# A change to a kernel

A Trainium2 kernel in raw Bass. Each change is traced through the code before it is run; then its result is given, and at the end why.

## The inputs

From the reference program:

~~~python
D_MODEL = 1024
BATCH = 1
SEQ = 256
DEPTH = 2
SSM_WIDTH = D_MODEL // 2
SSM_GROUP = 16
SSM_GROUPS = SSM_WIDTH // SSM_GROUP
SSM_STATE = 64
ATTN_WIDTH = D_MODEL - SSM_WIDTH
ATTN_HEAD_DIM = 64
ATTN_HEADS = ATTN_WIDTH // (2 * ATTN_HEAD_DIM)
IN_COLS = SSM_WIDTH + 3 * ATTN_WIDTH
D_FF = 2752
N_EXPERTS = 8
TOP_K = 2
D_FF_EXPERT = 3584
N_DENSE = (DEPTH + 1) // 2
N_MOE = DEPTH // 2
Q_BLOCK = 128
NORM_EPS = 1e-6
STEP_MIN = 1e-3
STEP_MAX = 1e-1
kernel_name = "hymba_style_s5_diffattn_moe_encoder"
~~~

The reference program's inputs, by name, type and shape:

~~~text
x: float32 [1, 256, 1024]
g_mix: float32 [2, 1024]
w_in: float32 [2, 1024, 2048]
ssm_lambda_re: float32 [2, 2, 32, 64]
ssm_lambda_im: float32 [2, 2, 32, 64]
ssm_log_step: float32 [2, 2, 32]
ssm_b_re: float32 [2, 2, 32, 64, 16]
ssm_b_im: float32 [2, 2, 32, 64, 16]
ssm_c_re: float32 [2, 2, 32, 16, 64]
ssm_c_im: float32 [2, 2, 32, 16, 64]
ssm_d: float32 [2, 512]
w_glu: float32 [2, 512, 512]
b_glu: float32 [2, 512]
g_ssm_out: float32 [2, 512]
lambda_q1: float32 [2, 64]
lambda_k1: float32 [2, 64]
lambda_q2: float32 [2, 64]
lambda_k2: float32 [2, 64]
g_subln: float32 [2, 128]
w_out: float32 [2, 1024, 1024]
g_ffn: float32 [2, 1024]
dense_w_gate: float32 [1, 1024, 2752]
dense_w_up: float32 [1, 1024, 2752]
dense_w_down: float32 [1, 2752, 1024]
w_router: float32 [1, 1024, 8]
b_router: float32 [1, 8]
moe_w_gate: float32 [1, 8, 1024, 3584]
moe_w_up: float32 [1, 8, 1024, 3584]
moe_w_down: float32 [1, 8, 3584, 1024]
g_final: float32 [1024]
~~~

## The kernel

This version passes the check below. Parts that the changes do not touch are left out, as marked.

~~~python
import math
from contextlib import ExitStack
import numpy as np
import concourse.bass as bass
from concourse import mybir
# ... lines 6 to 11 stand in the diff
D = 1024
KT = D // P
SEQ = 256
TT = SEQ // P
DEPTH = 2
SW = 512
FT = SW // P
GROUP, STATE = 16, 64
NG = SW // GROUP
GP = NG // 2
# ... lines 22 to 29 stand in the diff
INV2PI = 1.0 / (2.0 * math.pi)
# ... lines 31 to 34 left out
C_ID, C_ONE, C_TRI, C_DIST, C_T, C_SLOT, C_E8 = 0, 128, 256, 384, 896, 1152, 1280
# ... lines 36 to 42 stand in the diff
UL = len(UNITS)
FIRST = {}
# ... lines 45 to 50 stand in the diff
    who = UNITS[u % UL][1]
# ... lines 52 to 74 stand in the diff
            names = "abcd"[:len(shape)]
            sizes = dict(zip(names, shape))
# ... lines 77 to 87 left out
        S = part(0, 2, 2, 2)
        A = part(8, 2 * HEADS)
# ... lines 90 to 92 left out
        qT = sb("qT", [P, HEADS, SEQ])
        kT = sb("kT", [P, HEADS, SEQ])
        v = sb("v", [P, TT, 512])
        cat = sb("cat", [P, KT, SEQ])
        yt = sb("yt", [P, FT, SEQ])
# ... lines 98 to 128 stand in the diff
        def last_use(c):
            stage, k = [("zu", 1), ("zqkv", 1), ("zqkv", 3), ("zqkv", 5), ("glu", 1), ("out", 1), ("out", 3)][c % 7]
# ... lines 131 to 138 stand in the diff
            sp.dma_start(par[:], params).then_inc(s["in_par"], 16)
# ... lines 140 to 176 stand in the diff
            with sp.Fori(0, NE) as e:
# ... lines 178 to 187 stand in the diff
            sp.wait_ge(s["out_done"], 16)
        @block.gpsimd
# ... lines 190 to 199 stand in the diff
                    pool.wait_ge(s["scanned"], n + 1)
                    if n >= 2:
# ... lines 202 to 209 stand in the diff
            def link(ins):
                chain[0] += 1
                ins.then_inc(s["act_chain"], 1)
                act.wait_ge(s["act_chain"], chain[0])
            def full(u):
                act.wait_ge(s["unit_done"], u + 1)
            def norm_squares(m):
# ... lines 217 to 220 left out
                nc.scalar.activation(col[:, 8:10], col[:, 4:6], ACT.Sqrt).then_inc(s["small_act"], 1)
            def norm_empty(l, stage, gain):
                for k in (1, 3):
# ... lines 224 to 228 left out
                    ins.then_inc(s["emptied_act"], 1)
            def phases(l, i):
# ... lines 231 to 237 left out
                nc.scalar.activation(rnd[:], phase[:], ACT.Copy, bias=ROUND).then_inc(s["phase_ready"], 1)
            def trigs(l, i):
# ... lines 240 to 243 left out
                    act.wait_ge(s["rot2"], n - 1)
# ... lines 245 to 255 stand in the diff
                nc.scalar.activation(small[:, 3], small[:, 1], ACT.Exp)
                nc.scalar.activation(col[:, 12:14], col[:, 10:12], ACT.Exp).then_inc(s["small_act"], 1)
                act.wait_ge(s["small_dve"], 4 * l + 2)
                nc.scalar.activation(small[:, 5:7], small[:, 7:9], ACT.Sin, scale=-TWOPI).then_inc(s["small_act"], 1)
                if l == 0:
                    act.wait_ge(s["in_x"], 16)
                else:
                    act.wait_ge(s["dense_added"], 1)
                norm_squares(2 * l)
                norm_empty(l, "norm", Q_GMIX)
                for k in range(2):
                    u = unit(l, "zu", k)
                    full(u)
                    nc.scalar.activation(uT[:, 2 * k:2 * k + 2, :], ps[:, bank(u)].rearrange("p (a t) -> p a t", a=2),
                                         ACT.Copy).then_inc(s["emptied_act"], 1)
# ... lines 271 to 306 left out
                for h in range(HEADS):
                    u = unit(l, "at", h)
                    full(u)
                    nc.scalar.activation(AT[:, h], ps[:, bank(u)].rearrange("p (k t) -> p k t", k=TT),
                                         ACT.Copy).then_inc(s["emptied_act"], 1)
                for k in range(2):
# ... lines 313 to 316 left out
                    nc.scalar.activation(osq[:, k], pb, ACT.Square).then_inc(s["emptied_act"], 1)
                for k in range(2):
                    u = unit(l, "oss", k)
                    full(u)
                    nc.scalar.activation(sd[:, k], ps[:, bank(u)], ACT.Sqrt, bias=col[:, 18:19],
                                         scale=1.0 / (2 * HD)).then_inc(s["emptied_act"], 1)
                u = unit(l, "gss")
                full(u)
# ... lines 325 to 370 stand in the diff
        @block.vector
        def _(dve):
            chain = [0]
            def link(ins):
                chain[0] += 1
                ins.then_inc(s["dve_chain"], 1)
                dve.wait_ge(s["dve_chain"], chain[0])
            def full(u):
                dve.wait_ge(s["unit_done"], u + 1)
            ts, tt, stt = nc.vector.tensor_scalar, nc.vector.tensor_tensor, nc.vector.scalar_tensor_tensor
# ... lines 381 to 387 left out
            def norm_scale(m):
                dve.wait_ge(s["sumsq"], m + 1)
                ts(col[:, 4:6], col[:, 0:4:2], 1.0 / D, EPS, ALU.mult, ALU.add).then_inc(s["rstd"], 2)
# ... lines 391 to 498 left out
            def score(l, k):
# ... lines 500 to 506 left out
                stt(Sk, dist, -SLOPES[h], ps[:, bank(u)].rearrange("p (a t) -> p a t", a=TT),
                    ALU.mult, ALU.add).then_inc(s["emptied_dve"], 1)
                dve.wait_ge(s["emptied_dve"], emptied(u)[1])
                c = 64 + 4 * (h % 2) + 2 * m
                link(nc.vector.reduce_max(col[:, 34:36], Sk, axis=AX.X))
                ts(col[:, c:c + 2], col[:, 34:36], -1.0, None, ALU.mult).then_inc(s["score_ready"], 1)
            def attend(l, h):
# ... lines 514 to 522 left out
                for q in range(TT):
# ... lines 524 to 529 stand in the diff
                    dve.wait_ge(s["in_x"], 16)
# ... lines 531 to 542 left out
                for k in range(2):
                    who, n = emptied(unit(l, "glu", k))
                    dve.wait_ge(s["emptied_act"], n)
# ... lines 546 to 556 left out
                for k in range(2):
                    dve.wait_ge(s["emptied_act"], emptied(unit(l, "oss", k))[1])
# ... lines 559 to 562 left out
                dve.wait_ge(s["emptied_act"], emptied(unit(l, "gss"))[1])
# ... lines 564 to 568 left out
                for k in range(4):
                    u = unit(l, "out", k)
# ... lines 571 to 602 stand in the diff
            def wide(c):
                return col[:, c:c + TT].rearrange("p (a b) -> p a b", b=1).to_broadcast([P, TT, NE])
# ... lines 605 to 616 left out
            tt(col[:, 40:42], col[:, 52:54], col[:, 50:52], ALU.subtract).then_inc(s["routed_exp"], 1)
            tt(sel, oh0, oh1, ALU.add).then_inc(s["sel_ready"], 1)
            dve.wait_ge(s["ex_done"], 1)
# ... lines 620 to 625 left out
            dve.wait_ge(s["pos_done"], 1)
# ... lines 627 to 629 left out
            link(ts(rt[:, 7], rt[:, 6], -1.0 - CAP, None, ALU.add))
# ... lines 631 to 669 stand in the diff
            mm = nc.tensor.matmul
            def free(u):
                if u >= RINGN:
                    who, n = emptied(u - RINGN)
                    pe.wait_ge(s["emptied_act" if who == "A" else "emptied_dve"], n)
            def empty_wait(u):
                who, n = emptied(u)
                pe.wait_ge(s["emptied_act" if who == "A" else "emptied_dve"], n)
            def norm(l, stage, m):
                pe.wait_ge(s["hn_ready"], m + 1)
# ... lines 680 to 711 left out
            def outputs(l, i):
# ... lines 713 to 725 left out
                ins.then_inc(s["c_done"], 1)
            def zqkv(l, k):
                u = unit(l, "zqkv", k)
                if k % 2 == 0:
                    mix_wait(pe, chunk(l, 1 + k // 2))
                if k < 4:
                    project(l, u, chunk(l, 1 + k // 2), k % 2)
                else:
                    free(u)
                    t = k - 4
                    for f in range(KT):
# ... lines 737 to 781 stand in the diff
                norm(l, "norm", 2 * l)
                ht_ready(l, "norm")
                mix_wait(pe, chunk(l, 0))
                for k in range(2):
                    project(l, unit(l, "zu", k), chunk(l, 0), k)
                empty_wait(unit(l, "zu", 1))
                pe.wait_ge(s["in_b"], 16 * (l + 1))
# ... lines 789 to 798 left out
                pe.wait_ge(s["g_ready"], FT * (l + 1))
# ... lines 800 to 859 left out
                    ins.then_inc(s["unit_done"], 1)
# ... lines 861 to 867 stand in the diff
                    ins = mm(ps[:, 4, t * NE:(t + 1) * NE], hT[:, f, t * P:(t + 1) * P], wr[:, f, :],
                             start=(f == 0), stop=(f == KT - 1))
            ins.then_inc(s["lg_done"], 1)
            pe.wait_ge(s["sel_ready"], 1)
            tri = cst[:, C_TRI:C_TRI + P]
            mm(ps[:, 5, 0:NE], tri, rt[:, 4, 0], start=True, stop=True)
            mm(ps[:, 5, NE:2 * NE], ones, rt[:, 4, 0], start=True, stop=False)
# ... lines 875 to 915 stand in the diff
    p = np.arange(P)
# ... lines 917 to 925 left out
def kernel(**inputs):
# ... lines 927 to 934 left out
    def on_all(r):
        return np.broadcast_to(r[:, None, :], (r.shape[0], P, r.shape[1]))
    step = np.broadcast_to(a["ssm_log_step"][..., None], a["ssm_lambda_re"].shape)
    par = np.concatenate([
        by_feature(a["g_mix"], KT), by_feature(a["g_ffn"], KT), by_feature(a["ssm_d"], FT),
        by_feature(a["b_glu"], FT), by_feature(a["g_ssm_out"], FT), by_feature(a["g_subln"], 1),
        by_state(a["ssm_lambda_re"]), by_state(a["ssm_lambda_im"]), by_state(step),
        on_all(np.concatenate([a["lambda_q1"], a["lambda_k1"], a["lambda_q2"], a["lambda_k2"]], 1)),
        on_all(np.broadcast_to(a["b_router"], (DEPTH, NE)))], 2)
    rows = on_all(np.concatenate([a["g_final"], a["g_ffn"][1]])[None])[0]
    bmat = np.zeros((DEPTH, 4, 2, GROUP, FT, 2, 2, 2, STATE), f32)
    cmat = np.zeros((DEPTH, 2, STATE, 2, FT, 4, 2, 2, GROUP), f32)
    for r, (b, c) in enumerate((("ssm_b_re", "ssm_c_re"), ("ssm_b_im", "ssm_c_im"))):
        b6 = a[b].reshape(DEPTH, 2, FT, 4, 2, STATE, GROUP)
# ... lines 949 to 952 left out
    bmat = bmat.reshape(DEPTH, P, FT, 2, 2, P)
    cmat = cmat.reshape(DEPTH, P, 2, ST, 32)
    def chunks(w, kt, n):
        return w.reshape(DEPTH, kt, P, n, 512).transpose(0, 3, 2, 1, 4)
# ... lines 957 to 978 stand in the diff
    aps = [nc.dram_tensor(k, v.shape, F32, kind="ExternalInput").ap() for k, v in arrays.items()]
# ... lines 980 to 983 left out
~~~

## The check

Each version is built for the chip and then run in the instruction-level simulator with its race detector on. The run must end, and the outputs must be finite and agree with the reference within bounds. A version can fail by a data race, a semaphore race, a deadlock, NaN or inf, wrong values, a read of memory that it has not written, or a refusal by the build. The simulator fills memory that was never written with NaN and refuses most reads of bytes that still belong to an earlier tile. The race detector takes semaphore waits and drains, with what follows from them, as order. Queue order serves between TensorE's matmuls and transposes, except in the row-tile case below; on another engine it does not order a compute instruction's write after an earlier compute instruction's read, whatever the distance. It also counts as data races, when nothing orders them, two engines on one PSUM bank and 32-partition quadrant, reads included; two matmuls from different row tiles of one tiling mode into one bank and quadrant; and two Pool instructions in which different Q7 cores both read or both write the same 16 partitions, the cores being counted from each operand's start partition. A wait on an engine's compute instruction covers its earlier compute instructions. Most reads of SBUF or PSUM bytes last written under another tensor's name are refused, padding included.

## Change 1, to the kernel above

~~~diff
--- before.py
+++ after.py
@@ -6,6 +6,7 @@
 ALU = mybir.AluOpType
 ACT = mybir.ActivationFunctionType
 F32 = mybir.dt.float32
+F32R = mybir.dt.float32r
 I32 = mybir.dt.int32
 AX = mybir.AxisListType
 P = 128
@@ -22,8 +23,13 @@
 ST = GP * 2
 HEADS, HD = 4, 64
 DFF, DFF_E, NE = 2752, 3584, 8
-NF_D = -(-DFF // P)
-NF_E = DFF_E // P
+HC = 2 * P
+NC_D = -(-DFF // HC)
+NC_E = DFF_E // HC
+PIECE = 4 * 2 * HC
+RING = 6
+AHEAD = 4
+SKIP = 3
 CAP = P
 EPS = 1e-6
 ROUND = 1.5 * 2.0 ** 23
@@ -36,7 +42,6 @@
 C_N = 1296
 Q_GMIX, Q_GFFN, Q_D, Q_BGLU, Q_GSSM, Q_GSUB, Q_LRE, Q_LIM, Q_LS, Q_LQ, Q_BR = 0, 8, 16, 20, 24, 28, 29, 61, 93, 125, 381
 Q_N = Q_BR + NE
-R_GF, R_GM = 0, D
 UNITS = ([("norm", "D"), ("norm", "A")] * 2 + [("zu", "A")] * 2 + [("zqkv", "A")] * 6 + [("glu", "A")] * 2
          + [("scores", "D")] * 8 + [("at", "A")] * 4 + [("ot", "A")] * 2 + [("oss", "A")] * 2
          + [("gss", "A")] + [("out", "D")] * 4 + [("fnorm", "D"), ("fnorm", "A")] * 2)
@@ -45,6 +50,7 @@
 for _i, (_s, _) in enumerate(UNITS):
     FIRST.setdefault(_s, _i)
 RING0, RINGN = 4, 4
+SCATTER = (4, 5, 7, 4)
 def unit(l, stage, k=0):
     return l * UL + FIRST[stage] + k
 def emptied(u):
@@ -52,23 +58,42 @@
     return who, (u // UL) * sum(w == who for _, w in UNITS) + sum(w == who for _, w in UNITS[:u % UL + 1])
 def bank(u):
     return RING0 + u % RINGN
-def encoder(nc, x, consts, rows, params, bmat, cmat, wmix, wglu, wrouter, wdense, wmoe, out):
+def pieces_before(m):
+    return 3 * NC_D + 3 * NC_E * m
+def encoder(nc, x, consts, rows, params, bmat, cmat, wmix, wglu, wrouter, wffn, out):
     with ExitStack() as ctx:
+        scope = [ctx]
         def sb(name, shape, dt=F32):
-            return ctx.enter_context(nc.sbuf_tensor(name, shape, dt))
+            return scope[0].enter_context(nc.sbuf_tensor(name, shape, dt))
         def sem(name):
             return ctx.enter_context(nc.semaphore(name))
         ps = ctx.enter_context(nc.psum_tensor("ps", [P, 8, 512], F32))
         X = sb("X", [P, TT, D])
         hn = sb("hn", [P, TT, D])
         hT = sb("hT", [P, KT, SEQ])
-        ffw = sb("ffw", [P, 4, 3 * D])
-        mixw = sb("mixw", [P, 2, KT, 512])
+        raw = sb("raw", [P, RING, PIECE])
         cst = sb("cst", [P, C_N])
         par = sb("par", [P, DEPTH, Q_N])
+        wr = sb("wr", [P, KT, NE])
+        rt = sb("rt", [P, 8, TT, NE])
+        cnt = sb("cnt", [1, NE], I32)
+        col = sb("col", [P, 96])
+        scope[0] = ExitStack()
+        wh = sb("wh", [P, RING, PIECE], F32R)
+        wl = sb("wl", [P, RING, PIECE], F32R)
+        xh = sb("xh", [P, KT, SEQ], F32R)
+        xl = sb("xl", [P, KT, SEQ], F32R)
+        hidh = sb("hidh", [P, 2, SEQ], F32R)
+        hidl = sb("hidl", [P, 2, SEQ], F32R)
+        hv = sb("hv", [P, 2, HC])
+        pick = sb("pick", [P, 2, TT, CAP])
+        wT = sb("wT", [P, SEQ])
+        ybuf = sb("ybuf", [P, D])
+        scope[0].close()
+        scope[0] = ctx
+        mixw = sb("mixw", [P, 2, KT, 512])
+        bw = sb("bw", [P, FT, 2, 2, P])
         small = sb("small", [P, 16, ST])
-        bw = sb("bw", [P, FT, 2, 2, P])
-        row = bw[:].rearrange("p a b c n -> p (a b c n)")
         cw = sb("cw", [P, 2, ST, 32])
         work = sb("work", [P, 28 * SEQ])
         def part(at, *shape):
@@ -98,31 +123,22 @@
         yq = sb("yq", [P, FT, SEQ])
         th = sb("th", [P, FT, SEQ])
         sd = sb("sd", [P, 3, 512])
-        col = sb("col", [P, 96])
-        hid = sb("hid", [P, 2, SEQ])
-        sg = sb("sg", [P, 2, SEQ])
-        wr = sb("wr", [P, KT, NE])
-        rt = sb("rt", [P, 14, TT, NE])
-        cnt = sb("cnt", [1, NE], I32)
         craw = cat[:].rearrange("p (r a) (b n) -> p r (a b) n", r=2, n=32)
         ctmp = yt[:].rearrange("p a (b n) -> p (a b) n", n=32)
-        pick = kT[:, 0:2].rearrange("p a (b n) -> p a b n", b=TT)
-        wT = v[:, 0, 0:SEQ]
-        hg = hT
-        ybuf = qT[:].rearrange("p a t -> p (a t)")
         ident = cst[:, C_ID:C_ID + P]
         ones = cst[:, C_ONE:C_ONE + P]
-        names = """in_x in_cst in_row in_par in_b in_c in_glu in_wr out_done
+        names = """in_x in_cst in_par in_b in_c in_glu in_wr out_done
             unit_done emptied_act emptied_dve act_chain dve_chain pool_chain
             sumsq rstd hn_ready param_load small_act small_dve small_sin cw_ready
             phase_ready frac_ready trig_ready bu_ready bu_read scanned rot1 rot2 c_done  y_read
             gin gtanh g_ready q_ready qs_ready  score_ready exp_done att_ready sqo rms_o rms_y cat_ready
-            gu_done silu_done hid_ready down_done dense_added lg_done routed_exp ex_done picked gathered
-            wt_done hg_ready wt_ready acc_act acc_dve scattered added sel_ready pos_done tables_ready
+            hi_done lo_done piece_done xh_done xl_done
+            silu_done hv_ready turned hid_hi hid_lo dense_added lg_done routed_exp ex_done picked weighed gathered
+            wt_done wt_ready acc_act acc_dve scattered added mixer_done gain_in sel_ready pos_done tables_ready
             xh_ready final_ready fin_out lamb_in lamb_ex col_ready""".split()
         s = {n: sem(n) for n in names}
         mix_full = [sem(f"mix_full{i}") for i in range(2)]
-        ff_full = [sem(f"ff_full{i}") for i in range(4)]
+        raw_full = [sem(f"raw_full{i}") for i in range(RING)]
         block = ctx.enter_context(nc.Block())
         def chunk(l, k):
             return 7 * l + k
@@ -131,8 +147,37 @@
             return unit(c // 7, stage, k)
         def mix_wait(eng, c):
             eng.wait_ge(mix_full[c % 2], 16 * (c // 2 + 1))
-        def tile_no(m, f):
-            return NF_D + NF_E * m + f
+        class Stack:
+            def __init__(self, m):
+                self.moe, self.n = m is not None, NC_D if m is None else NC_E
+                self.shift = 0 if self.moe else SKIP
+                self.m = 0 if m is None else m
+                self.q0, self.c0, self.k0 = (3 * NC_D, NC_D, (3 * NC_D + SKIP) // RING) if self.moe else (0, 0, 0)
+            def slot(self, j):
+                return (j + self.shift) % RING
+            def piece(self, j, g):
+                return self.m * (3 * NC_E) + g * RING + (self.q0 + j)
+            def chunk(self, c, g):
+                return self.m * NC_E + g * 2 + (self.c0 + c)
+            def loads(self, j, g):
+                turns = self.m * (3 * NC_E // RING) + g + (self.k0 + (j + self.shift) // RING)
+                return turns * 16 + (0 if self.slot(j) < SKIP else 16)
+            def walk(self, eng, step):
+                order = [("A", 0), ("B", 0)]
+                for c in range(1, self.n):
+                    order += [("A", c), ("B", c), ("D", c - 1)]
+                order.append(("D", self.n - 1))
+                turns = (self.n - 1) // 2
+                for j in range(8):
+                    step(j, 0, *order[j])
+                with eng.Fori(1, turns) as g:
+                    for j in range(2, 8):
+                        step(j, g, *order[j])
+                for j in range(2 + 6 * turns, 3 * self.n):
+                    step(j, 0, *order[j])
+        def at_least(eng, what, n):
+            if not isinstance(n, int) or n > 0:
+                eng.wait_ge(s[what], n)
         @block.sync
         def _(sp):
             sp.dma_start(X[:], x).then_inc(s["in_x"], 16)
@@ -140,37 +185,38 @@
             sp.dma_start(cst[:], consts).then_inc(s["in_cst"], 16)
             def mix(l, k):
                 c = chunk(l, k)
-                if c >= 2:
+                if c >= 2 and k != 0:
                     sp.wait_ge(s["unit_done"], last_use(c - 2) + 1)
                 if k == 4:
                     sp.dma_start(mixw[:, c % 2, 0:FT], wglu[l]).then_inc(mix_full[c % 2], 16)
                 else:
                     sp.dma_start(mixw[:, c % 2], wmix[l, k - (k > 4)]).then_inc(mix_full[c % 2], 16)
-            def ffn_tile(src, slot, free=None):
+            def load(slot, index, free):
                 if free is not None:
-                    sp.wait_ge(s["down_done"], free)
-                sp.dma_start(ffw[:, slot], src).then_inc(ff_full[slot], 16)
+                    sp.wait_ge(s["lo_done"], free)
+                src = wffn[index] if isinstance(index, int) else wffn[bass.ds(index, 1)].rearrange("a p n -> p (a n)")
+                sp.dma_start(raw[:, slot], src).then_inc(raw_full[slot], 16)
             mix(0, 0)
             mix(0, 1)
             sp.dma_start(wr[:], wrouter).then_inc(s["in_wr"], 16)
-            for f in range(4):
-                ffn_tile(wdense[f], (f + 2) % 4)
+            for q in range(RING):
+                load((q + SKIP) % RING, q, None)
             for k in range(2, 7):
                 mix(0, k)
-            mix(1, 0)
-            mix(1, 1)
-            with sp.Fori(1, NF_D // 4) as g:
-                for t in range(4):
-                    ffn_tile(wdense[bass.ds(4 * g + t, 1)].rearrange("a p n -> p (a n)"), (t + 2) % 4, 4 * g + (t - 3))
-            for f in range(NF_D // 4 * 4, NF_D):
-                ffn_tile(wdense[f], (f + 2) % 4, f - 3)
-            for f in range(4):
-                ffn_tile(wmoe[f], f, tile_no(0, f) - 3)
-            for k in range(2, 7):
+            with sp.Fori(1, 3 * NC_D // RING) as g:
+                for j in range(RING):
+                    load((j + SKIP) % RING, RING * g + j, RING * g + (j - RING + 1))
+            for q in range(3 * NC_D // RING * RING, 3 * NC_D):
+                load((q + SKIP) % RING, q, q - RING + 1)
+            base = 3 * NC_D
+            for j in range(RING):
+                load(j, base + j, base + j - RING + 1)
+            sp.wait_ge(s["piece_done"], base)
+            for k in range(7):
                 mix(1, k)
-            with sp.Fori(1, NE * NF_E // 4) as g:
-                for t in range(4):
-                    ffn_tile(wmoe[bass.ds(4 * g + t, 1)].rearrange("a p n -> p (a n)"), t, 4 * g + (tile_no(0, t) - 3))
+            with sp.Fori(1, NE * 3 * NC_E // RING) as g:
+                for j in range(RING):
+                    load(j, RING * g + (base + j), RING * g + (base + j - RING + 1))
             sp.wait_ge(s["tables_ready"], 1)
             m = sp.alloc_register("sp_pass")
             sp.reg_mov(m, NE)
@@ -178,10 +224,10 @@
                 c = sp.value_load(cnt[0:1, bass.ds(e, 1)], min_val=0, max_val=SEQ)
                 with sp.If(c > CAP):
                     n = sp.snap(m, min_val=NE, max_val=2 * NE)
-                    with sp.Fori(0, NF_E // 4) as g:
-                        for t in range(4):
-                            ffn_tile(wmoe[bass.ds(NF_E * e + 4 * g + t, 1)].rearrange("a p n -> p (a n)"), t,
-                                     NF_E * n + 4 * g + (tile_no(0, t) - 3))
+                    with sp.Fori(0, 3 * NC_E // RING) as g:
+                        for j in range(RING):
+                            load(j, 3 * NC_E * e + RING * g + (base + j),
+                                 3 * NC_E * n + RING * g + (base + j - RING + 1))
                     sp.reg_add(m, m, 1)
             sp.wait_ge(s["final_ready"], 1)
             sp.dma_start(out, hn[:]).then_inc(s["out_done"], 16)
@@ -190,10 +236,8 @@
         def _(pool):
             for l in range(DEPTH):
                 if l:
-                    pool.wait_ge(s["bu_ready"], ST)
+                    pool.wait_ge(s["piece_done"], 3 * NC_D)
                 pool.dma_start(bw[:], bmat[l]).then_inc(s["in_b"], 16)
-                if l:
-                    pool.wait_ge(s["hn_ready"], 2)
                 pool.dma_start(craw[:], cmat[l]).then_inc(s["in_c"], 16)
                 for i in range(ST):
                     n = ST * l + i
@@ -202,8 +246,10 @@
                         pool.wait_ge(s["c_done"], n - 1)
                     nc.gpsimd.tensor_tensor(ro2[:, i % 2], st[:, i % 2, ::-1, :], trig[:, i % 2, 2:0:-1, :],
                                             ALU.mult).then_inc(s["rot2"], 1)
-            pool.wait_ge(s["bu_ready"], ST * DEPTH)
-            pool.dma_start(row[:], rows).then_inc(s["in_row"], 16)
+            pool.wait_ge(s["mixer_done"], 1)
+            pool.dma_start(ybuf[:], rows[:, 0:D]).then_inc(s["gain_in"], 16)
+            pool.wait_ge(s["xh_ready"], 1)
+            pool.dma_start(ybuf[:], rows[:, D:2 * D]).then_inc(s["gain_in"], 16)
         @block.scalar
         def _(act):
             chain = [0]
@@ -245,11 +291,38 @@
                 nc.scalar.activation(trig[:, i % 2, 0], frac[:, 1], ACT.Sin, scale=-TWOPI)
                 nc.scalar.activation(trig[:, i % 2, 1], frac[:, 0], ACT.Sin, scale=-TWOPI)
                 nc.scalar.activation(trig[:, i % 2, 2], frac[:, 0], ACT.Sin, scale=TWOPI).then_inc(s["trig_ready"], 1)
+            def upper(stack, j, g):
+                q, slot = stack.piece(j, g), stack.slot(j)
+                act.wait_ge(raw_full[slot], stack.loads(j, g))
+                at_least(act, "piece_done", q - (RING - 1))
+                nc.scalar.activation(wh[:, slot], raw[:, slot], ACT.Copy).then_inc(s["hi_done"], 1)
+            def stream(stack, nt, more, middle=None):
+                w = nt * P
+                def hidden_upper(c, g):
+                    act.wait_ge(s["turned"], stack.chunk(c, g) + 1)
+                    nc.scalar.activation(hidh[:, :, 0:w], ps[:, 6, 0:2 * w].rearrange("p (a t) -> p a t", a=2),
+                                         ACT.Copy).then_inc(s["hid_hi"], 1)
+                def step(j, g, kind, c):
+                    if more or j + AHEAD < 3 * stack.n:
+                        upper(stack, j + AHEAD, g)
+                    if kind == "A" and c:
+                        hidden_upper(c - 1, g)
+                    if kind == "B":
+                        k = stack.chunk(c, g)
+                        act.wait_ge(s["piece_done"], stack.piece(j, g) + 1)
+                        at_least(act, "turned", k)
+                        b = c % 2 if nt == 1 else 0
+                        nc.scalar.activation(hv[:, 0:nt], ps[:, b:b + nt, 0:HC], ACT.Silu).then_inc(s["silu_done"], 1)
+                    if j == 3 * stack.n - 1:
+                        hidden_upper(c, g)
+                        if middle:
+                            middle()
+                stack.walk(act, step)
             for l in range(DEPTH):
                 if l == 0:
                     act.wait_ge(s["in_par"], 16)
                 else:
-                    act.wait_ge(s["c_done"], ST * l)
+                    act.wait_ge(s["dense_added"], 1)
                 pr = par[:, l]
                 nc.scalar.activation(small[:, 0], pr[:, Q_LS:Q_LS + ST], ACT.Exp).then_inc(s["small_act"], 1)
                 act.wait_ge(s["small_dve"], 4 * l + 1)
@@ -325,46 +398,51 @@
                 nc.scalar.activation(sd[:, 2, 0:SEQ], ps[:, bank(u), 0:SEQ], ACT.Sqrt, bias=col[:, 19:20],
                                      scale=1.0 / SW).then_inc(s["emptied_act"], 1)
                 act.wait_ge(s["emptied_dve"], emptied(unit(l, "out", 3))[1])
+                stack = Stack(None if l == 0 else 0)
                 norm_squares(2 * l + 1)
+                upper(stack, 0, 0)
+                upper(stack, 1, 0)
                 norm_empty(l, "fnorm", Q_GFFN)
-                def silu(T, t, w):
-                    act.wait_ge(s["gu_done"], T + 1)
-                    if not isinstance(T, int) or T >= 2:
-                        act.wait_ge(s["hid_ready"], T - 1)
-                    nc.scalar.activation(sg[:, t % 2, 0:w], ps[:, t % 2, 0:w], ACT.Silu).then_inc(s["silu_done"], 1)
                 if l == 0:
-                    for f in range(4):
-                        silu(f, f, SEQ)
-                    with act.Fori(1, NF_D // 4) as g:
-                        for t in range(4):
-                            silu(4 * g + t, t, SEQ)
-                    for f in range(NF_D // 4 * 4, NF_D):
-                        silu(f, f, SEQ)
+                    act.wait_ge(s["emptied_dve"], emptied(unit(l, "fnorm", 2))[1])
+                    act.wait_ge(s["emptied_act"], emptied(unit(l, "fnorm", 3))[1])
+                    nc.scalar.activation(xh[:], hT[:], ACT.Copy).then_inc(s["xh_done"], 1)
+                for j in range(2, AHEAD):
+                    upper(stack, j, 0)
+                if l == 0:
+                    stream(stack, TT, False)
             act.wait_ge(s["routed_exp"], 1)
             nc.scalar.activation(col[:, 44:46], col[:, 40:42], ACT.Exp).then_inc(s["ex_done"], 1)
-            def expert(m):
+            def gather(m):
                 act.wait_ge(s["gathered"], m + 1)
-                nc.scalar.activation(hg[:, :, 0:CAP], ps[:, 4:6].rearrange("p b (a t) -> p (b a) t", a=4),
-                                     ACT.Copy).then_inc(s["hg_ready"], 1)
-                act.wait_ge(s["wt_done"], m + 1)
-                nc.scalar.activation(wT[:], ps[:, 6, 0:SEQ], ACT.Copy).then_inc(s["wt_ready"], 1)
-                with act.Fori(0, NF_E // 4) as g:
-                    for t in range(4):
-                        silu(NF_E * m + 4 * g + (NF_D + t), t, CAP)
-                act.wait_ge(s["down_done"], NF_E * m + (NF_D + NF_E))
-                if not isinstance(m, int) or m:
-                    act.wait_ge(s["scattered"], 2 * m)
+                nc.scalar.activation(xh[:, :, 0:CAP], ps[:, 4:6].rearrange("p b (a t) -> p (b a) t", a=4),
+                                     ACT.Copy).then_inc(s["xh_done"], 1)
+            def expert(m, more):
+                stack = Stack(m)
+                def middle():
+                    act.wait_ge(s["wt_done"], m + 1)
+                    nc.scalar.activation(wT[:], ps[:, 7, 0:SEQ], ACT.Copy).then_inc(s["wt_ready"], 1)
+                    if more:
+                        gather(m + 1)
+                stream(stack, 1, more, middle)
+                act.wait_ge(s["piece_done"], stack.piece(3 * NC_E, 0))
                 nc.scalar.activation(ybuf[:, 0:512], ps[:, 2], ACT.Copy).then_inc(s["acc_act"], 1)
-            expert(0)
-            with act.Fori(1, NE) as e:
-                expert(e)
+            gather(0)
+            expert(0, True)
+            with act.Fori(1, NE - 1) as e:
+                expert(e, True)
+            expert(NE - 1, False)
             act.wait_ge(s["tables_ready"], 1)
             m = act.alloc_register("act_pass")
             act.reg_mov(m, NE)
             with act.Fori(0, NE) as e:
                 c = act.value_load(cnt[0:1, bass.ds(e, 1)], min_val=0, max_val=SEQ)
                 with act.If(c > CAP):
-                    expert(act.snap(m, min_val=NE, max_val=2 * NE))
+                    n = act.snap(m, min_val=NE, max_val=2 * NE)
+                    for j in range(AHEAD):
+                        upper(Stack(n), j, 0)
+                    gather(n)
+                    expert(n, False)
                     act.reg_add(m, m, 1)
             act.wait_ge(s["xh_ready"], 1)
             norm_squares(2 * DEPTH)
@@ -524,6 +602,33 @@
                     ins = stt(A[:, 2 * h + q], S[:, b, 0, q], col[:, 80 + q:81 + q], A[:, 2 * h + q],
                               ALU.mult, ALU.add)
                 ins.then_inc(s["att_ready"], 1)
+            def lower(stack, j, g):
+                dve.wait_ge(s["hi_done"], stack.piece(j, g) + 1)
+                slot = stack.slot(j)
+                tt(wl[:, slot], raw[:, slot], wh[:, slot].bitcast(F32), ALU.subtract).then_inc(s["lo_done"], 1)
+            def stream(stack, nt, more, early=None, middle=None):
+                w = nt * P
+                def hidden_lower(c, g):
+                    dve.wait_ge(s["hid_hi"], stack.chunk(c, g) + 1)
+                    tt(hidl[:, :, 0:w], ps[:, 6, 0:2 * w].rearrange("p (a t) -> p a t", a=2),
+                       hidh[:, :, 0:w].bitcast(F32), ALU.subtract).then_inc(s["hid_lo"], 1)
+                def step(j, g, kind, c):
+                    if more or j + AHEAD < 3 * stack.n:
+                        lower(stack, j + AHEAD, g)
+                    if kind == "A" and c:
+                        hidden_lower(c - 1, g)
+                    if kind == "B":
+                        k = stack.chunk(c, g)
+                        dve.wait_ge(s["silu_done"], k + 1)
+                        b = c % 2 if nt == 1 else 0
+                        tt(hv[:, 0:nt], hv[:, 0:nt], ps[:, b:b + nt, HC:2 * HC], ALU.mult).then_inc(s["hv_ready"], 1)
+                    if j == 1 and early:
+                        early()
+                    if j == 3 * stack.n - 1:
+                        hidden_lower(c, g)
+                        if middle:
+                            middle()
+                stack.walk(dve, step)
             for l in range(DEPTH):
                 if l == 0:
                     dve.wait_ge(s["in_par"], 16)
@@ -571,32 +676,30 @@
                     full(u)
                     xs = X[:, k % 2, (k // 2) * 512:(k // 2) * 512 + 512]
                     tt(xs, xs, ps[:, bank(u)], ALU.add).then_inc(s["emptied_dve"], 1)
+                stack = Stack(None if l == 0 else 0)
                 norm_scale(2 * l + 1)
+                if l:
+                    nc.vector.memset(col[:, 61:62], 0.0).then_inc(s["mixer_done"], 1)
+                lower(stack, 0, 0)
                 norm_empty(l, "fnorm", Q_GFFN)
-                def hidden(T, t, w, up):
-                    dve.wait_ge(s["silu_done"], T + 1)
-                    if not isinstance(T, int) or T >= 2:
-                        dve.wait_ge(s["down_done"], T - 1)
-                    tt(hid[:, t % 2, 0:w], sg[:, t % 2, 0:w], ps[:, t % 2, up:up + w],
-                       ALU.mult).then_inc(s["hid_ready"], 1)
                 if l == 0:
-                    for f in range(4):
-                        hidden(f, f, SEQ, SEQ)
-                    with dve.Fori(1, NF_D // 4) as g:
-                        for t in range(4):
-                            hidden(4 * g + t, t, SEQ, SEQ)
-                    for f in range(NF_D // 4 * 4, NF_D):
-                        hidden(f, f, SEQ, SEQ)
-                    dve.wait_ge(s["down_done"], NF_D)
+                    dve.wait_ge(s["emptied_dve"], emptied(unit(l, "fnorm", 2))[1])
+                    dve.wait_ge(s["xh_done"], 1)
+                    tt(xl[:], hT[:], xh[:].bitcast(F32), ALU.subtract).then_inc(s["xl_done"], 1)
+                for j in range(1, AHEAD):
+                    lower(stack, j, 0)
+                if l == 0:
+                    stream(stack, TT, False)
+                    dve.wait_ge(s["piece_done"], 3 * NC_D)
                     for t in range(TT):
                         xs = X[:, t].rearrange("p (a n) -> p a n", a=2)
                         ins = tt(xs, xs, ps[:, 2 + 2 * t:4 + 2 * t], ALU.add)
                     ins.then_inc(s["dense_added"], 1)
                     dve.wait_ge(s["dense_added"], 1)
-            dve.wait_ge(s["in_row"], 16)
+            dve.wait_ge(s["gain_in"], 16)
             full(unit(DEPTH - 1, "fnorm", 3))
             for t in range(TT):
-                link(tt(hn[:, t], hn[:, t], row[:, R_GM:R_GM + D], ALU.mult))
+                link(tt(hn[:, t], hn[:, t], ybuf[:], ALU.mult))
             dve.wait_ge(s["lg_done"], 1)
             e8 = cst[:, C_E8:C_E8 + 16].rearrange("p (a e) -> p a e", a=TT)
             lg, oh0, oh1, tmp, sel, gate = (rt[:, j] for j in range(6))
@@ -631,39 +734,62 @@
             link(ts(rt[:, 6], rt[:, 6], -1.0, None, ALU.add))
             nc.vector.tensor_copy(cnt[:], ps[0:1, 5, TT * NE:TT * NE + NE]).then_inc(s["tables_ready"], 1)
             dve.wait_ge(s["tables_ready"], 1)
-            def expert(m, e, part):
-                if not isinstance(m, int) or m:
-                    dve.wait_ge(s["wt_done"], m)
+            def find(m, e, part, weighted):
                 slot = cst[:, C_SLOT:C_SLOT + CAP]
                 e = slice(e, e + 1) if isinstance(e, int) else bass.ds(e, 1)
+                at_least(dve, "wt_done" if weighted else "gathered", m)
                 for t in range(TT):
-                    ts(pick[:, 0, t], slot, rt[:, 6 + part, t, e], None, ALU.is_equal)
-                    ins = ts(pick[:, 1, t], slot, rt[:, 6 + part, t, e], rt[:, 5, t, e], ALU.is_equal, ALU.mult)
-                ins.then_inc(s["picked"], 1)
-                with dve.Fori(0, NF_E // 4) as g:
-                    for t in range(4):
-                        hidden(NF_E * m + 4 * g + (NF_D + t), t, CAP, CAP)
-                dve.wait_ge(s["down_done"], NF_E * m + (NF_D + NF_E))
+                    if weighted:
+                        ins = ts(pick[:, 1, t], slot, rt[:, 6 + part, t, e], rt[:, 5, t, e], ALU.is_equal, ALU.mult)
+                    else:
+                        ins = ts(pick[:, 0, t], slot, rt[:, 6 + part, t, e], None, ALU.is_equal)
+                ins.then_inc(s["weighed" if weighted else "picked"], 1)
+            def gather(m):
+                dve.wait_ge(s["xh_done"], m + 2)
+                tt(xl[:, :, 0:CAP], ps[:, 4:6].rearrange("p b (a t) -> p (b a) t", a=4),
+                   xh[:, :, 0:CAP].bitcast(F32), ALU.subtract).then_inc(s["xl_done"], 1)
+            def add(m):
+                for k in range(2 * TT):
+                    dve.wait_ge(s["scattered"], 2 * TT * m + (k + 1))
+                    xs = X[:, k // 2, (k % 2) * 512:(k % 2) * 512 + 512]
+                    tt(xs, xs, ps[:, SCATTER[k]], ALU.add).then_inc(s["added"], 1)
+            def expert(m, e, part, prev, more):
+                def early():
+                    if prev:
+                        add(m - 1)
+                    find(m, e, part, True)
+                    if more:
+                        find(m + 1, e + 1, 0, False)
+                stack = Stack(m)
+                stream(stack, 1, more, early, (lambda: gather(m + 1)) if more else None)
+                dve.wait_ge(s["piece_done"], stack.piece(3 * NC_E, 0))
                 nc.vector.tensor_copy(ybuf[:, 512:D], ps[:, 3]).then_inc(s["acc_dve"], 1)
-                for t in range(TT):
-                    dve.wait_ge(s["scattered"], 2 * m + (t + 1))
-                    xs = X[:, t].rearrange("p (a n) -> p a n", a=2)
-                    tt(xs, xs, ps[:, 4 + 2 * t:6 + 2 * t], ALU.add).then_inc(s["added"], 1)
-            expert(0, 0, 0)
-            with dve.Fori(1, NE) as e:
-                expert(e, e, 0)
+            find(0, 0, 0, False)
+            gather(0)
+            expert(0, 0, 0, False, True)
+            with dve.Fori(1, NE - 1) as e:
+                expert(e, e, 0, True, True)
+            expert(NE - 1, NE - 1, 0, True, False)
+            add(NE - 1)
             m = dve.alloc_register("dve_pass")
             dve.reg_mov(m, NE)
             with dve.Fori(0, NE) as e:
                 c = dve.value_load(cnt[0:1, bass.ds(e, 1)], min_val=0, max_val=SEQ)
                 with dve.If(c > CAP):
-                    expert(dve.snap(m, min_val=NE, max_val=2 * NE), e, 1)
+                    n = dve.snap(m, min_val=NE, max_val=2 * NE)
+                    for j in range(AHEAD):
+                        lower(Stack(n), j, 0)
+                    find(n, e, 1, False)
+                    gather(n)
+                    expert(n, e, 1, False, False)
+                    add(n)
                     dve.reg_add(m, m, 1)
             nc.vector.memset(col[:, 60:61], 0.0).then_inc(s["xh_ready"], 1)
             norm_scale(2 * DEPTH)
             dve.wait_ge(s["hn_ready"], 2 * DEPTH + 1)
+            dve.wait_ge(s["gain_in"], 32)
             for t in range(TT):
-                ins = tt(hn[:, t], hn[:, t], row[:, R_GF:R_GF + D], ALU.mult)
+                ins = tt(hn[:, t], hn[:, t], ybuf[:], ALU.mult)
             ins.then_inc(s["final_ready"], 1)
         @block.tensor
         def _(pe):
@@ -737,45 +863,50 @@
                         ins = mm(ps[:, bank(u), :], hT[:, f, t * P:(t + 1) * P], mixw[:, chunk(l, 3) % 2, f, :],
                                  start=(f == 0), stop=(f == KT - 1))
                     ins.then_inc(s["unit_done"], 1)
-            def gate_up(T, t, w, src):
-                slot = (t + 2) % 4 if w == SEQ else t
-                pe.wait_ge(ff_full[slot], full_count(T, t, w))
-                if not isinstance(T, int) or T >= 2:
-                    pe.wait_ge(s["hid_ready"], T - 1)
-                for g in range(2):
-                    for f in range(KT):
-                        ins = mm(ps[:, t % 2, g * w:(g + 1) * w], ffw[:, slot, (g * KT + f) * P:(g * KT + f + 1) * P],
-                                 src[:, f, 0:w], start=(f == 0), stop=(f == KT - 1))
-                ins.then_inc(s["gu_done"], 1)
-            def full_count(T, t, w):
-                if w == SEQ:
-                    return 16 * (T // 4 + 1) if isinstance(T, int) else (T - t) * 4 + 16
-                held = (NF_D + 2 - t - 1) // 4 + 1 if t < 2 else NF_D // 4
-                held = sum((f + 2) % 4 == t for f in range(NF_D))
-                return (T - (NF_D + t)) * 4 + 16 * (held + 1)
-            def down(T, t, w, first, last):
-                slot = (t + 2) % 4 if w == SEQ else t
-                pe.wait_ge(s["hid_ready"], T + 1)
-                for k in range(w // P):
-                    for n in range(2):
-                        ins = mm(ps[:, 2 + 2 * k + n], hid[:, t % 2, k * P:(k + 1) * P],
-                                 ffw[:, slot, 2 * D + n * 512:2 * D + (n + 1) * 512], start=first, stop=last)
-                ins.then_inc(s["down_done"], 1)
-            def stream(base, nf, w, src):
-                gate_up(base + 0, 0, w, src)
-                groups = (nf - 1) // 4
-                def four(T0, first):
-                    for t in range(4):
-                        gate_up(T0 + (t + 1), (t + 1) % 4, w, src)
-                        down(T0 + t, t, w, first and t == 0, False)
-                four(base + 0, True)
-                with pe.Fori(1, groups) as g:
-                    four(4 * g + base, False)
-                n = nf - 4 * groups
-                for t in range(n):
-                    if t + 1 < n:
-                        gate_up(base + (4 * groups + t + 1), t + 1, w, src)
-                    down(base + (4 * groups + t), t, w, False, t == n - 1)
+            def stream(stack, nt, after_b0=None, middle=None):
+                halves = ((xh, wh), (xl, wh), (xh, wl))
+                def turn(c, g):
+                    pe.wait_ge(s["hv_ready"], stack.chunk(c, g) + 1)
+                    for a in range(2):
+                        for t in range(nt):
+                            ins = nc.tensor.transpose(ps[:, 6, (a * nt + t) * P:(a * nt + t + 1) * P],
+                                                      hv[:, t, a * P:(a + 1) * P], ident)
+                    ins.then_inc(s["turned"], 1)
+                def step(j, g, kind, c):
+                    q, slot, k = stack.piece(j, g), stack.slot(j), stack.chunk(c, g)
+                    if j == 3 * stack.n - 1:
+                        turn(c, g)
+                        if middle:
+                            middle()
+                    pe.wait_ge(s["lo_done"], q + 1)
+                    if kind == "D":
+                        pe.wait_ge(s["hid_lo"], k + 1)
+                        first, last = j == 4, j == 3 * stack.n - 1
+                        for a in range(2):
+                            for t in range(nt):
+                                for i, (x2, w2) in enumerate(((hidh, wh), (hidl, wh), (hidh, wl))):
+                                    for n in range(2):
+                                        at = a * D + n * 512
+                                        ins = mm(ps[:, 2 + 2 * t + n], x2[:, a, t * P:(t + 1) * P],
+                                                 w2[:, slot, at:at + 512], start=first and isinstance(g, int)
+                                                 and a == 0 and i == 0, stop=last and a == 1 and i == 2)
+                        ins.then_inc(s["piece_done"], 1)
+                        return
+                    if kind == "A":
+                        at_least(pe, "hv_ready", k if nt == TT else k - 1)
+                    for t in range(nt):
+                        b = t if nt == TT else c % 2
+                        for f in range(4):
+                            fx = f + (4 if kind == "B" else 0)
+                            for i, (x2, w2) in enumerate(halves):
+                                ins = mm(ps[:, b], x2[:, fx, t * P:(t + 1) * P], w2[:, slot, f * 512:(f + 1) * 512],
+                                         start=(fx == 0 and i == 0), stop=(fx == KT - 1 and i == 2))
+                    ins.then_inc(s["piece_done"], 1)
+                    if kind == "A" and c:
+                        turn(c - 1, g)
+                    if j == 1 and after_b0:
+                        after_b0()
+                stack.walk(pe, step)
             for l in range(DEPTH):
                 if l == 0:
                     pe.wait_ge(s["in_cst"], 16)
@@ -861,7 +992,8 @@
                 norm(l, "fnorm", 2 * l + 1)
                 ht_ready(l, "fnorm")
                 if l == 0:
-                    stream(0, NF_D, SEQ, hT)
+                    pe.wait_ge(s["xl_done"], 1)
+                    stream(Stack(None), TT)
             pe.wait_ge(s["in_wr"], 16)
             for t in range(TT):
                 for f in range(KT):
@@ -875,41 +1007,53 @@
             mm(ps[:, 5, NE:2 * NE], tri, rt[:, 4, 1], start=False, stop=True)
             mm(ps[:, 5, 2 * NE:3 * NE], ones, rt[:, 4, 0], start=True, stop=False)
             mm(ps[:, 5, 2 * NE:3 * NE], ones, rt[:, 4, 1], start=False, stop=True).then_inc(s["pos_done"], 1)
-            def expert(m):
+            def gather(m, added):
                 pe.wait_ge(s["picked"], m + 1)
-                if not isinstance(m, int) or m:
-                    pe.wait_ge(s["added"], 2 * m)
+                at_least(pe, "added", added)
                 for f in range(KT):
                     for t in range(TT):
                         ins = mm(ps[:, 4 + f // 4, (f % 4) * P:(f % 4 + 1) * P], hn[:, t, f * P:(f + 1) * P],
                                  pick[:, 0, t], start=(t == 0), stop=(t == TT - 1))
                 ins.then_inc(s["gathered"], 1)
-                for t in range(TT):
-                    ins = nc.tensor.transpose(ps[:, 6, t * P:(t + 1) * P], pick[:, 1, t], ident)
-                ins.then_inc(s["wt_done"], 1)
-                pe.wait_ge(s["hg_ready"], m + 1)
-                if not isinstance(m, int) or m:
-                    pe.wait_ge(s["acc_act"], m)
-                    pe.wait_ge(s["acc_dve"], m)
-                stream(NF_E * m + NF_D, NF_E, CAP, hg)
+            def scatter(m):
                 pe.wait_ge(s["wt_ready"], m + 1)
                 pe.wait_ge(s["acc_act"], m + 1)
                 pe.wait_ge(s["acc_dve"], m + 1)
-                for t in range(TT):
-                    for n in range(2):
-                        ins = mm(ps[:, 4 + 2 * t + n], wT[:, t * P:(t + 1) * P], ybuf[:, n * 512:(n + 1) * 512],
-                                 start=True, stop=True)
-                    ins.then_inc(s["scattered"], 1)
-            expert(0)
-            with pe.Fori(1, NE) as e:
-                expert(e)
+                for k in range(2 * TT):
+                    if k == 3:
+                        pe.wait_ge(s["added"], 2 * TT * m + 1)
+                    t, n = k // 2, k % 2
+                    mm(ps[:, SCATTER[k]], wT[:, t * P:(t + 1) * P], ybuf[:, n * 512:(n + 1) * 512],
+                       start=True, stop=True).then_inc(s["scattered"], 1)
+            def expert(m, prev, more):
+                def middle():
+                    pe.wait_ge(s["weighed"], m + 1)
+                    if prev:
+                        pe.wait_ge(s["added"], 2 * TT * m)
+                    for t in range(TT):
+                        ins = nc.tensor.transpose(ps[:, 7, t * P:(t + 1) * P], pick[:, 1, t], ident)
+                    ins.then_inc(s["wt_done"], 1)
+                    if more:
+                        gather(m + 1, 2 * TT * m)
+                pe.wait_ge(s["xl_done"], m + 2)
+                stream(Stack(m), 1, (lambda: scatter(m - 1)) if prev else None, middle)
+            gather(0, 0)
+            expert(0, False, True)
+            with pe.Fori(1, NE - 1) as e:
+                expert(e, True, True)
+            expert(NE - 1, True, False)
+            scatter(NE - 1)
             pe.wait_ge(s["tables_ready"], 1)
             m = pe.alloc_register("pe_pass")
             pe.reg_mov(m, NE)
             with pe.Fori(0, NE) as e:
                 c = pe.value_load(cnt[0:1, bass.ds(e, 1)], min_val=0, max_val=SEQ)
                 with pe.If(c > CAP):
-                    expert(pe.snap(m, min_val=NE, max_val=2 * NE))
+                    n = pe.snap(m, min_val=NE, max_val=2 * NE)
+                    pe.wait_ge(s["added"], 2 * TT * n)
+                    gather(n, 2 * TT * n)
+                    expert(n, False, False)
+                    scatter(n)
                     pe.reg_add(m, m, 1)
 def constants():
     c = np.zeros((P, C_N), np.float32)
@@ -957,22 +1101,25 @@
     wmix = np.concatenate([chunks(a["w_in"], KT, 4), chunks(a["w_out"], KT, 2)], 1)
     wglu = chunks(a["w_glu"], FT, 1)[:, 0]
     wrouter = a["w_router"][0].reshape(KT, P, NE).transpose(1, 0, 2)
-    def ffn(gate, up, down, nf):
+    def ffn(gate, up, down, nch):
         n, _, dff = gate.shape
-        w = np.zeros((n, nf, P, 3, KT, P), f32)
-        pad = nf * P - dff
-        for j, g in enumerate((gate, up)):
-            g = np.pad(g, ((0, 0), (0, 0), (0, pad))) if pad else g
-            w[:, :, :, j] = g.reshape(n, KT, P, nf, P).transpose(0, 3, 2, 1, 4)
-        dn = np.pad(down, ((0, 0), (0, pad), (0, 0))) if pad else down
-        w[:, :, :, 2] = dn.reshape(n, nf, P, KT, P)
-        return w.reshape(n * nf, P, 3 * D)
-    wdense = ffn(a["dense_w_gate"], a["dense_w_up"], a["dense_w_down"], NF_D)
-    wmoe = ffn(a["moe_w_gate"][0], a["moe_w_up"][0], a["moe_w_down"][0], NF_E)
+        pad = ((0, 0), (0, 0), (0, nch * HC - dff))
+        gu = np.stack([np.pad(w, pad).reshape(n, 2, 4, P, nch, HC) for w in (gate, up)])
+        gu = gu.transpose(1, 5, 2, 4, 3, 0, 6).reshape(n, nch, 2, P, PIECE)
+        dn = np.pad(down, ((0, 0), pad[2], (0, 0))).reshape(n, nch, 2, P, D).transpose(0, 1, 3, 2, 4)
+        dn = dn.reshape(n, nch, P, PIECE)
+        out = [gu[:, 0, 0], gu[:, 0, 1]]
+        for c in range(1, nch):
+            out += [gu[:, c, 0], gu[:, c, 1], dn[:, c - 1]]
+        out.append(dn[:, nch - 1])
+        return np.stack(out, 1).reshape(n * 3 * nch, P, PIECE)
+    wffn = np.concatenate([
+        ffn(a["dense_w_gate"], a["dense_w_up"], a["dense_w_down"], NC_D),
+        ffn(a["moe_w_gate"][0], a["moe_w_up"][0], a["moe_w_down"][0], NC_E)])
     arrays = {
         "x_in": a["x"][0].reshape(TT, P, D).transpose(1, 0, 2),
         "consts": constants(), "rows": rows, "params": par.transpose(1, 0, 2), "bmat": bmat, "cmat": cmat,
-        "wmix": wmix, "wglu": wglu, "wrouter": wrouter, "wdense": wdense, "wmoe": wmoe,
+        "wmix": wmix, "wglu": wglu, "wrouter": wrouter, "wffn": wffn,
     }
     arrays = {k: np.ascontiguousarray(v, dtype=f32) for k, v in arrays.items()}
     nc = bacc.Bacc("TRN2", target_bir_lowering=False, num_devices=1)
~~~

### Trace

1. Diff by hunk.
   - Constants: `HC`=256, `NC_D`=11, `NC_E`=14, `PIECE`=2048, `RING`=6, `AHEAD`=4, `SKIP`=3.
   - Allocation: `raw` persistent. A closed scope holds `wh, wl, xh, xl, hidh, hidl, hv, pick, wT, ybuf`, and `mixw, bw, small, cw, work...` then reuse its bytes.
   - Semaphores: `hi_done, lo_done, piece_done, turned, hid_hi, hid_lo` and others; `raw_full[6]`.
   - `Stack`/`walk`: indices for pieces, slots and loads.
   - SP: one stream of loads guarded by `lo_done`; layer 1 mixer loads after `piece_done`.
   - Pool: waits moved, `rows` loaded into `ybuf` in two halves.
   - Scalar: `upper`, `stream`, `gather`. Vector: `lower`, `stream`, `find`, `add`. Tensor: three-product matmuls, turns in bank 6, scatter in banks 4, 5, 7, 4.
   - Host: `wffn` packed by piece.

2. Space. Persistent bytes per partition: X, hn and hT 24576, raw 49152, cst 5184, par 3112 (3136 padded), wr 256, rt 512, cnt 32, col 384: 83232. Scoped: wh and wl 98304, xh and xl 16384, hidh, hidl, hv and pick 8192, wT 1024, ybuf 4096: 128000. The total is 211232 against about 208 KiB (about 212,800). It fits by about 1,600 bytes. The printed mixer tensors come to 118784, which is below 128000; lines 90 to 92 are left out.

3. Does FFN 0 overwrite mixer data in use? `upper(stack, 0, 0)` follows `act.wait_ge(s["emptied_dve"], emptied(unit(l, "out", 3))[1])`, so every projection matmul has read `mixw` and `cat`. The Vector engine reaches `lower` after `full(u)` for out 3, and that matmul follows the data the Vector engine made. In the other direction SP and Pool wait for `piece_done` 33, and Scalar for `dense_added`. The printed lines order this reuse.

4. Walk for the dense stack, n=11, 33 pieces. `turns` = (11-1)//2 = 5. Steps j=0..7 run with g=0, then `eng.Fori(1, turns)` gives g=1..4 with j=2..7, which are real pieces 8 to 31, then j=32 alone. The order is A1,B1,D0,A2,B2,D1 per turn, and chunk g*2+c agrees. All 33 pieces are visited once by the Tensor engine.

5. Slots and load counts. Piece 0 is in slot 3 with count 16; piece 3 in slot 0 with turns=1, count 16; piece 9 in slot 0, count 32. These match `load((q + SKIP) % RING, q, None)` and the loop. Piece 33 goes to slot 0 as its sixth load, and Stack(0) asks for k0=(33+3)//6=6, count 96. That agrees.

6. Does the lookahead stop at the end of the dense stack? The guard is `if more or j + AHEAD < 3 * stack.n: upper(stack, j + AHEAD, g)`, with `more` False. Inside the loop j is at most 7, so 11 < 33 always holds, whatever g is. First trip g=1: pieces 12 to 17. Last trip g=4: j=2 gives 24+6=30, j=3 gives 31, j=4 gives 32, j=5 gives 24+9=33, j=6 gives 34, j=7 gives 35. Pieces 33, 34 and 35 do not belong to the dense stack. Tail j=32: 36 < 33 is false.

7. Does this hang? Upper 33 has slot (9+3)%6=0 and wants loads 4+2=6, count 96. SP issues load 33 after `lo_done` 28, before its wait for `piece_done`, so it arrives. `piece_done` 28 is also reached. The Vector stream has the same guard and lowers 33 to 35. Nothing blocks; after FFN 0 both `hi_done` and `lo_done` stand at 36, not 33.

8. Does layer 1 account for those three? Both engines restart: Scalar runs `upper(stack, 0, 0)`, `upper(stack, 1, 0)` and then 2, 3 for Stack(0), pieces 33 to 36 again. Vector runs `lower(stack, 0, 0)` and 1 to 3 again. Nothing subtracts 3. From there each count is three ahead of its piece.

9. Consequence at SP. After the layer 1 mixes, loop g=1 loads piece 39 into slot 0 with free = 39-5 = 34, piece 40 on 35, piece 41 on 36. All are met by the dense overshoot. So the DMA of 39 overwrites `raw[:, 0]` without waiting for the layer 1 read of piece 33. Scalar's `act.wait_ge(raw_full[slot], stack.loads(j, g))` asks slot 0 for 96, already met by load 33, and so does not order load 39. The DMA write and Scalar's read of `raw[:, 0]` are unordered. Depending on timing the read finds piece 39 instead of 33.

10. Consequence at Vector. `lower(Stack(0), 0, 0)` waits for `hi_done` 34, already at 36. Scalar's second `upper(0)` writes `wh[:, 0]`, whose bytes meanwhile belonged to `mixw`. Vector passes after its norm scale, and nothing orders its read after that write. That is a second race, and possibly a read of bytes last written as `mixw`. Scalar's copy of 2048 elements costs about 1.9 µs by the Trainium skill's ScalarE page (186 ns + 0.833 per element), so an overlap is likely.

11. The MoE stacks: n=14, turns=6, last g=5, j=7 gives 30+11=41, inside 42; tail j=38..41 is guarded correctly. Only the dense stack, with odd n, overshoots.

12. Other places. In the dense part `xh` waits for both halves of `hT`, and `xl` waits for `xh_done`. The down banks 2 to 5 start at j=4, g=0, a=0, i=0 only, so no second start clears the accumulation. Bank 6 turns wait for `hid_lo` of the previous chunk through the D step. The scatter's second use of bank 4 is held by `added` 2*TT*m+1. No earlier failure appears.

13. Weighing. The lookahead guard ignores g, so three extra conversions push `hi_done` and `lo_done` ahead by three on every schedule. The first lasting effect is the load of piece 39 into `raw` slot 0, unordered with the layer 1 read, followed by the read of `wh` slot 0 unordered with its write. Wrong values or a read under a stale name would follow from the same cause, but the missing order should be met first. The forecast is a data race.

Verdict before the run: it fails with a data race (chance of passing: 4 in 100).

### Result

The version failed with a data race.

~~~text
RaceCondition: Single-core race (core 0)
READ(raw) without proper synchronization with prior op WRITE(raw) that updates raw_full0 to 112, but this READ only waited on raw_full0 >= 96. The prior op is SDMA packets on HWDGE queue of SP (qSPDynamicHW) engines 0,1,2,3,4,5,6,7,8,9,10,11,12,13,14,15 (#57 on engine 0).
Prior Instruction I-187 :  SP DMACopy out=[dt.float32@raw_set:[[12288, 128], [1, 2048]], R64[SP_bcreg0_lo:SP_bcreg0_hi]] in=[dt.float32@wffn_set:R[SP_tmp_185][[2048, 128], [1, 2048]], R64[SP_bcreg0_lo:SP_bcreg0_hi]] queue=qSPDynamicHW mode=Copy oob_is_err=True cce_op=AluOpType.bypass single_packet=False ant_dge_precooked=True  update:S[raw_full0]+=16
Current Instruction I-1629 : ACT Activation wait:S[piece_done]>=28 out=[dt.float32r@wh_set:[[12288, 128], [1, 2048]]] in=[dt.float32@raw_set:[[12288, 128], [1, 2048]], 0, 1, 0] func=ActivationFunctionType.Copy  update:S[hi_done]++1
~~~

## Trying a fix

Steps 6 to 9 found this fault. `I-1629`, with `piece_done>=28` and `raw_full0 >= 96`, is Scalar's layer 1 `upper(stack, 0, 0)` for piece 33; `I-187`, raising `raw_full0` to 112, is SP's load of piece 39. The dense walk must not loop over trips whose lookahead passes its end.

~~~diff
--- before.py
+++ after.py
@@ -168,5 +168,5 @@
                     order += [("A", c), ("B", c), ("D", c - 1)]
                 order.append(("D", self.n - 1))
-                turns = (self.n - 1) // 2
+                turns = (self.n - 2) // 2
                 for j in range(8):
                     step(j, 0, *order[j])
~~~

For n=11 the loop now runs g=1 to 3, ending at piece 25 with lookahead 29; pieces 26 to 32 follow with a plain `j`, where the guard stops after piece 32. `hi_done` and `lo_done` end at 33, which also orders the `wh` reads. For n=14 `turns` stays 6. Slots, chunks and load counts hold with g=0. The expert phase lies past the first failure, so a hidden second fault is the main risk; its printed waits recount cleanly. Chance of passing: 82 in 100.

The patched version gave wrong values.

~~~text
output 0 (1, 256, 1024): relative error 2.992e-02 (under 2e-2 is asked for); farthest at (0, 43, 77): 3.6930086612701416 for 4.01293420791626
~~~

### A second try, on top of the first

The first fault is gone: the run reached its outputs with no race, and a fault that it hid now shows. Relative error is 2.992e-02, and at (0, 43, 77) 3.693 stands for 4.013. The host packs `rows` as `a["g_final"]`, then `a["g_ffn"][1]`. The old code took `R_GM` = D for the expert input and `R_GF` = 0 for the output. The change dropped both names, and Pool loads `rows[:, 0:D]` after `mixer_done`, `rows[:, D:2 * D]` after `xh_ready`. So the Vector engine multiplies the expert input by the final gain, and the output by layer 1's FFN gain. The router reads `hT`, whose gain comes from `par`, so it is untouched. A repair must exchange the two slices; doing it at the two loads leaves the host layout as it was.

~~~diff
--- before.py
+++ after.py
@@ -248,7 +248,7 @@
                                             ALU.mult).then_inc(s["rot2"], 1)
             pool.wait_ge(s["mixer_done"], 1)
+            pool.dma_start(ybuf[:], rows[:, D:2 * D]).then_inc(s["gain_in"], 16)
+            pool.wait_ge(s["xh_ready"], 1)
             pool.dma_start(ybuf[:], rows[:, 0:D]).then_inc(s["gain_in"], 16)
-            pool.wait_ge(s["xh_ready"], 1)
-            pool.dma_start(ybuf[:], rows[:, D:2 * D]).then_inc(s["gain_in"], 16)
         @block.scalar
         def _(act):
~~~

The expert input now gets `g_ffn[1]` and the output `g_final`, as before the change. Size, destination, waits and `gain_in` counts of both loads are the same, so no order or space is touched. The modest error fits gains that differ by a few percent, which the printed lines do not show. The packing, the three products and the turns recount correctly, so a second source of error is the lesser risk. Chance of passing: 91 in 100.

The patched version passed the check.

The passing run confirms both mends together; the second patch was not tested alone, and nothing ran on a chip. The patches cure both faults, add no wait and give up no overlap; one more dense turn is written out. The guard in both streams still omits `g`: with `turns` as patched it holds for `AHEAD` up to 4, and 5 would break it at n=14. That the router's gain comes "from `par`" rests partly on left-out lines.

## Why change 1 failed

The deciding rule is in the code: a cumulative count frees a slot safely only if no read of a piece is still to come when the count passes that piece. Here pieces 33 to 35 were counted in the dense stack and then read and counted again in layer 1. Before the change each tile raised `down_done` once, in the stack that owned it, with no conversion ahead, so the count stood at `NF_D` when the dense stack ended. A chip would be harmed: the DMA page of the Trainium skill makes the completion semaphore the ordering, and here the wait is met by the earlier load (not run).

The second fault has a rule of its own: a packed row must be read at the offset at which the host wrote it. Before the change the whole of `rows` lay in SBUF and the names `R_GM` and `R_GF` chose the half at each use. With one buffer filled twice, the order of the loads makes that choice. Every wait can hold while the values are wrong, so only the comparison with the reference finds it, and a chip would compute the same wrong product.

The trace in hindsight. The forecast was right, and steps 6, 7 and 9 decided it. Step 8 is false in "pieces 33 to 36 again": the overshoot covers 33 to 35, so 36 is converted for the first time. Step 10's second race on `wh` follows from the same counts; the message does not show it, and the patched version does not have it. The space sum of step 2 rests partly on left-out lines; no run gave a space refusal.

The trace missed a separate fault, the swapped gains: step 1 names the load of `rows` in two halves but does not compare their order with the host's. It showed as wrong values once the race was gone, and the patched version, with the loads exchanged, passed.

To carry over. When a pipelined loop with a runtime index issues work ahead, evaluate its end guard with the loop index included at the last trip, and compare the final semaphore counts with those the next stage assumes, above all for an odd chunk count. When named offsets into a packed buffer give way to separate loads, match each slice to the host's packing and to its use.
